# A change to a kernel

A Trainium2 kernel in raw Bass for eight cores. Each change is traced through the code before it is run; then its result is given, and at the end why.

## The inputs

From the reference program:

~~~python
D_MODEL = 1024
BATCH = 1
SEQ = 16384
DEPTH = 1
DEC_BATCH = 128
DEC_SEQ = 8
PAST_LEN = 16384
N_HEADS = 16
N_KV_HEADS = 4
HEAD_DIM = D_MODEL // N_HEADS
GROUP = N_HEADS // N_KV_HEADS
ATTN_WIDTH = N_HEADS * HEAD_DIM
KV_WIDTH = N_KV_HEADS * HEAD_DIM
WINDOW = 128
BLOCK = 128
ROPE_THETA = 10000.0
CONV_WIDTH = D_MODEL
CONV_K = 3
N_META = 16
EPS = 1e-6
NEG_INF = -1e30
IN_SIZES = (ATTN_WIDTH, KV_WIDTH, KV_WIDTH, ATTN_WIDTH,
            CONV_WIDTH, CONV_WIDTH, CONV_WIDTH, CONV_WIDTH, D_MODEL, D_MODEL)
IN_WIDTH = sum(IN_SIZES)
def setup_inputs(seed: int = 0) -> dict:
    key = jax.random.key(seed)
    ks = jax.random.split(key, 16)
    f32 = jnp.float32
    nrm = lambda k, shape, scale=1.0: jax.random.normal(k, shape, f32) * scale
    return {
        'x_prompt': nrm(ks[0], (BATCH, SEQ, D_MODEL)),
        'x_sample': nrm(ks[1], (DEC_BATCH, DEC_SEQ, D_MODEL)),
        'cache_k': nrm(ks[2], (DEPTH, DEC_BATCH, WINDOW, N_KV_HEADS, HEAD_DIM)),
        'cache_v': nrm(ks[3], (DEPTH, DEC_BATCH, WINDOW, N_KV_HEADS, HEAD_DIM)),
        'state_conv': nrm(ks[4], (DEPTH, DEC_BATCH, CONV_K - 1, CONV_WIDTH)),
        'meta_tokens': nrm(ks[5], (N_META, D_MODEL)),
        'norm_w': 1.0 + nrm(ks[6], (DEPTH, D_MODEL), 0.02),
        'w_in': nrm(ks[7], (DEPTH, D_MODEL, IN_WIDTH), D_MODEL ** -0.5),
        'q_norm_w': 1.0 + nrm(ks[8], (DEPTH, HEAD_DIM), 0.02),
        'k_norm_w': 1.0 + nrm(ks[9], (DEPTH, HEAD_DIM), 0.02),
        'sinks': nrm(ks[10], (DEPTH, N_HEADS)),
        'conv_w': nrm(ks[11], (DEPTH, CONV_K, CONV_WIDTH), CONV_K ** -0.5),
        'w_proj_a': nrm(ks[12], (DEPTH, ATTN_WIDTH, D_MODEL), ATTN_WIDTH ** -0.5),
        'w_proj_b': nrm(ks[13], (DEPTH, CONV_WIDTH, D_MODEL), CONV_WIDTH ** -0.5),
        'w_out': nrm(ks[14], (DEPTH, D_MODEL, D_MODEL), D_MODEL ** -0.5),
    }
~~~

## The kernel

This version passes the check below. Parts that the changes do not touch are left out, as marked.

~~~python
import contextlib
import itertools
import numpy as np
import concourse.bass as bass
import concourse.mybir as mybir
from concourse.bass_utils import run_bass_kernel_spmd
F32 = mybir.dt.float32
BF16 = mybir.dt.bfloat16
AF = mybir.ActivationFunctionType
ALU = mybir.AluOpType
AX = mybir.AxisListType
D = 1024
NCORES = 8
NSEQ = 16
EPS = 1e-6
PAST_LEN = 16384
N_META = 16
IN_W = 8704
OFF = {"q": 0, "k": 1024, "v": 1280, "za": 1536, "b": 2560, "c": 3584, "h": 4608,
       "zb": 5632, "ga": 6656, "gb": 7680}
SAMPLE, HALO, NU = 16, 17, 18
TOK = NU * 128
XU = [SAMPLE, HALO] + list(range(16))
NX = len(XU)
QU = [SAMPLE] + list(range(16))
QITEMS = [("kv", u) for u in XU] + [("q0", u) for u in QU] + [("q1", u) for u in QU]
NQ = len(QITEMS)
QLAG = 4
Q_WEIGHT = {"kv": 1.0, "q0": 2.0, "q1": 2.0}
TILES = [(2048, 128, 130)] + [(t * 512, 512, 512) for t in range(4)]
NB = 8 * len(TILES)
PRE_J, Q_J = 2, 7
ITEMS = [(0, 0), (0, 1), (1, 0), (1, 1)] + [(j, t) for t in range(2, 5) for j in range(PRE_J)]
ITEMS += [(j, t) for j in range(PRE_J, 8) for t in range(5)]
ITEM = {jt: k for k, jt in enumerate(ITEMS)}
K_PRE, K_Q = PRE_J * 5, Q_J * 5
KINDS = ("c", "h", "zb", "b")
STEPS = [(u, gp) for u in [SAMPLE] + list(range(16)) for gp in range(2)]
NS = len(STEPS)
NF = 2 + 32
LEAD = 3
RING = 8
Q_SMALL = 0.6
Q_FULL_TILES = (4 + Q_SMALL) * (Q_J - PRE_J) - 2.2
def fill_of(i):
    f = i + LEAD
    return f if 0 <= f < NF else None
def make_plan():
    plan = []
    due = []
    def add(*ev):
        plan.append(ev)
        for d in list(due):
            d[0] -= 1
            if d[0] <= 0:
                due.remove(d)
                plan.append(d[1])
    def conv(k, e):
        add("B", k, e)
        if k < NB and ITEMS[k][1] == 4:
            due.append([2, ("W", 4 * ITEMS[k][0] + e + RING)])
    def steps():
        for k in range(NB + 1):
            for e in range(4 if k < NB else 3):
                yield k, e
    todo = steps()
    for ch in range(4):
        plan.append(("W", ch))
    after = {(0, e): 2 + e for e in range(4)}
    for t in range(2, 5):
        k = ITEM[1, t - 1]
        for n, ke in enumerate(((k - 1, 2), (k - 1, 3), (k, 0), (k, 1))):
            after[ke] = 2 + 4 * (t - 1) + n
    add("X", 0)
    add("X", 1)
    for k, e in itertools.islice(todo, 4 * K_PRE):
        conv(k, e)
        if (k, e) in after:
            x = after[k, e]
            add("X", x)
            if x == 3:
                plan += [("W", ch) for ch in range(4, RING)]
            if x in (10, 14):
                add("L", "wq%d" % (x // 4 - 2))
    add("L", "masks")
    t, load, full = 0, 0.0, 0
    weight = [Q_WEIGHT[q[0]] for q in QITEMS] + [1.0] * QLAG
    total = sum(weight)
    for k, e in itertools.islice(todo, 4 * (K_Q - K_PRE)):
        conv(k, e)
        full += 0.25 if ITEMS[k][1] else 0.25 * Q_SMALL
        while t < NQ + QLAG and load < total * full / Q_FULL_TILES:
            add("Q", t)
            load += weight[t]
            if t == NX:
                add("L", "wq2")
            elif t == NX + 18:
                add("L", "wza1")
            elif t == NQ:
                add("L", "wza0")
            elif t == NQ + QLAG - 1:
                add("L", "cache")
            t += 1
    done, rest = 0.0, 4 * (NB - K_Q)
    for i in range(-LEAD, NS + 2):
        add("S0", i)
        add("T", i - 2)
        add("F", i)
        add("S1", i)
        if i < 0:
# ... lines 111 to 125 left out
def build_program():
    nc = bass.Bass("TRN2", target_bir_lowering=False)
    def din(name, shape):
        return nc.dram_tensor(name, shape, F32, kind="ExternalInput").ap()
    def dout(name, shape):
        return nc.dram_tensor(name, shape, F32, kind="ExternalOutput").ap()
# ... lines 132 to 159 left out
    BASE = 16512
    R1 = 145600
    R2 = R1 + 13696
    def sb(name, off, shape, dt=F32):
        return nc.alloc_sbuf_tensor_at("s_" + name, shape, dt, offset=BASE + off)
    plan = make_plan()
    with contextlib.ExitStack() as st:
        def sem(name):
            return st.enter_context(nc.semaphore("s_" + name))
        pair = [st.enter_context(nc.psum_tensor("p_pair%d" % i, [128, 2, 512], F32)) for i in range(4)]
        def bank(i):
            return pair[i // 2][:, i % 2, :]
        def bank_bf(i, n):
            return bank(i).bitcast(BF16)[:, 0:n * 128].rearrange("p (a b) -> p a b", b=128)
        def conv_bank(k, e):
            return (6, 7, 0, 1)[e] if k < K_Q else (6, 7, 6, 7)[e]
        XT_BANK, Q_BANK, QT_BANK = (4, 5), (2, 3, 5), 4
        SC, PVO, ZA_BANK, OT_BANK = pair[0], pair[1], 4, 5
        xnT = sb("xnT", 0, [128, 8, TOK], BF16)
        qT = sb("qT", 36864, [128, 8, 2176], BF16)
        obT = sb("obT", 71680, [128, 8, 2176], BF16)
        ident = sb("ident", 106496, [128, 128], BF16)
        masks = sb("masks", 106752, [128, 4, 128], BF16)
        cmask = sb("cmask", 107776, [128, 8], BF16)
        wqk = sb("wqk", 107808, [128, 2, 64])
        esink = sb("esink", 108320, [128, 16])
        esink_s = sb("esink_s", 108384, [128, 4])
        convw = sb("convw", 108416, [128, 8, 3])
        stT = sb("stT", 108512, [128, 128, 2])
        ssx = [sb("ssx%d" % i, 109536 + 32 * i, [128, 1]) for i in range(2)]
        rsx = [sb("rsx%d" % i, 109600 + 32 * i, [128, 1]) for i in range(2)]
        ssq = [sb("ssq%d" % i, 109664 + 32 * i, [128, 8]) for i in range(2)]
        rq = [sb("rq%d" % i, 109728 + 32 * i, [128, 8]) for i in range(2)]
        den = [sb("den%d" % i, 109792 + 32 * i, [128, 8]) for i in range(2)]
        cpo = sb("cpo", 109856, [128, 8, 2])
        convh = sb("convh", 109920, [128, 8, 3])
        KT = sb("KT", 110592, [128, NU, 2, 128], BF16)
        V65 = sb("V65", 119808, [128, NU, 4, 65], BF16)
        ring = [sb("ring%d" % i, 129216 + 2048 * i, [128, 8, 128], BF16) for i in range(RING)]
        xbuf = [sb("xbuf%d" % i, 80384 + 4096 * i, [128, D]) for i in range(4)]
        xnb = [sb("xnb%d" % i, 96768 + 2048 * i, [128, D], BF16) for i in range(2)]
        nwb = sb("nwb", 100864, [128, D])
        cbuf = sb("cbuf", R1, [128, 520])
        ybuf = sb("ybuf", R1 + 2080, [128, 512])
        gbuf = sb("gbuf", R1 + 4128, [128, 512])
        ubuf = [sb("ubuf%d" % i, R1 + 6176 + 2080 * i, [128, 514]) for i in range(3)]
        us = [sb("us%d" % i, R1 + 12416 + 640 * i, [128, 16, 10]) for i in range(2)]
        cso = stT
        wqkv = [sb("wqkv%d" % i, R2 + 8192 * i, [128, 8, 512], BF16) for i in range(2)]
        rot = sb("rot", R2 + 16384, [128, NU, 2, 64])
        QO = R2 + 25600
# ... lines 211 to 220 left out
        za = [sb("za%d" % i, R2 + (32896, 16384)[i], [128, 8, 256]) for i in range(2)]
        za_s = sb("za_s", 102144 if K_Q < NB else 129216 + 6 * 2048, [128, 8, 128])
        PT = [sb("PT%d" % i, R2 + 41088 + 4096 * i, [128, 2, 2, 512], BF16) for i in range(2)]
        th = sb("th", R2 + 49280, [128, 512])
# ... lines 225 to 228 left out
        sgb = [sb("sgb%d" % i, 114688 + 2048 * i, [128, 512]) for i in range(2)]
        m1 = [sb("m1_%d" % i, 118784 + 2048 * i, [128, 512]) for i in range(2)]
        m2 = [sb("m2_%d" % i, 122880 + 2048 * i, [128, 512]) for i in range(2)]
        xo = [sb("xo%d" % i, R1 + 51200 + 4096 * i, [128, D]) for i in range(3)]
        xo += [sb("xo%d" % (i + 3), 4096 * i, [128, D]) for i in range(9)]
        NXO = len(xo)
        d_nw, d_cw, d_const, d_rot, d_id, d_copy = sem("nw_full"), sem("convw_full"), sem("const_full"), sem("rot_full"), sem("id_full"), sem("copied")
        d_x = [sem("x%d_full" % i) for i in range(4)]
        d_wq = [sem("wqkv%d_full" % i) for i in range(3)]
        d_ring = [sem("ring%d_full" % i) for i in range(RING)]
        d_ck, d_mask, d_wza, d_wo = sem("cache_full"), sem("masks_full"), sem("wza_full"), sem("wo_full")
        d_kv = {15: sem("kv15_stored"), SAMPLE: sem("kv16_stored")}
        d_conv = sem("conv_stored")
        d_xo = [sem("xo%d_full" % i) for i in range(NXO)]
        d_y = [sem("y%d_stored" % i) for i in range(NXO)]
        s_xsq, s_xln, s_xrt, s_xn, s_xtr, s_xev = (sem("x_squared"), sem("x_log"), sem("x_rinv"), sem("x_normed"),
                                                   sem("x_turned"), sem("x_evicted"))
        s_qmm, s_sq, s_v, s_vf, s_ssum, s_qln, s_rq = (sem("q_mm"), sem("q_squared"), sem("v_evicted"), sem("v_f32"),
                                                       sem("q_ssum"), sem("q_log"), sem("q_rinv"))
        s_rp, s_rs, s_qn, s_kf, s_qtr, s_qev = (sem("rope_products"), sem("rope_sum"), sem("q_normed"), sem("k_f32"),
                                                sem("q_turned"), sem("q_evicted"))
        s_tab, s_ones = sem("tables_scaled"), sem("ones_done")
        s_b = [sem("%s_mm" % n) for n in KINDS]
        s_cev, s_u, s_y0, s_y1, s_y2, s_y3 = (sem("c_evicted"), sem("u_done"), sem("tap2"), sem("tap1"), sem("tap0"),
                                              sem("conv_b"))
        s_usin, s_car, s_e1, s_e2, s_sz, s_g, s_ob = (sem("state_in"), sem("carried"), sem("zb_exp"), sem("zb_log"),
                                                      sem("zb_sig"), sem("zb_gate"), sem("ob_done"))
        s_cpo, s_cso, s_half = sem("conv_p_out"), sem("conv_s_out"), sem("half_taps")
        s_es, s_sc, s_exp, s_msk, s_pv = sem("esink_done"), sem("scores"), sem("exp"), sem("masked"), sem("pv")
        s_den, s_ri, s_on, s_atr, s_gate = sem("den"), sem("den_inv"), sem("o_normed"), sem("o_turned"), sem("o_gated")
        s_za, s_th, s_zg = sem("za_mm"), sem("za_tanh"), sem("za_gate")
        s_ga, s_pa, s_gb, s_pb = sem("ga_mm"), sem("pa_mm"), sem("gb_mm"), sem("pb_mm")
        s_sa, s_sb, s_m1, s_m2, s_mix = sem("sig_a"), sem("sig_b"), sem("gated_a"), sem("gated_b"), sem("mixed")
        s_o, s_ya = sem("o_mm"), sem("y_added")
        def ucol(u):
            return slice(u * 128, (u + 1) * 128)
        def heads(ap, n):
            return ap[:, 0:n * 64].rearrange("p (h d) -> p h d", d=64)
        def halves(ap):
            return ap.rearrange("p (h t d) -> p h t d", t=2, d=32)
        def products(n):
            return tCS[n % 2][:, :, 0:n_heads(n) * 64]
        def n_heads(n):
            return 4 if QITEMS[n][0] == "kv" else 8
        def next_u(k):
            j, t = ITEMS[k]
            return ubuf[ITEM[j, t + 1] % 3]
        def n_carry(k):
            j, t = ITEMS[k]
            return len([i for i in range(ITEM[j, t - 1] + 1) if ITEMS[i][1] in (1, 2, 3)])
        def sync_program(e):
            def load_x(i):
                if i >= 4:
                    e.wait_ge(s_xn, i - 3)
                e.dma_start(out=xbuf[i % 4][:], in_=xin[XU[i] * 128:(XU[i] + 1) * 128, :]).then_inc(d_x[i % 4], 16)
            load_x(0)
            e.dma_start(out=nwb[:], in_=norm_w.unsqueeze(0).broadcast_to([128, D])).then_inc(d_nw, 16)
# ... lines 286 to 312 left out
            def load_xo(i):
                e.dma_start(out=xo[i % NXO][:], in_=xin[QU[i] * 128:(QU[i] + 1) * 128, :]).then_inc(d_xo[i % NXO], 16)
# ... lines 315 to 334 left out
        def tensor_program(e):
            e.wait_ge(d_id, 16)
            for ev in plan:
                if ev[0] == "X":
                    i = ev[1]
                    e.wait_ge(s_xn, i + 1)
                    if i >= 2:
                        e.wait_ge(s_xev, i - 1)
                    tp = bank_bf(XT_BANK[i % 2], 8)
                    for k in range(8):
                        ins = e.transpose(out=tp[:, k, :], in_=xnb[i % 2][:, k * 128:(k + 1) * 128], identity=ident[:])
                    ins.then_inc(s_xtr, 1)
                elif ev[0] == "B" and ev[1] < NB:
                    _, k, ty = ev
# ... lines 349 to 351 left out
                    if t == 0:
                        e.wait_ge(d_ring[ch % RING], 16 * (ch // RING + 1))
                    if ty == 0:
                        if k < K_PRE:
                            e.wait_ge(s_xev, 2 + 4 * t)
                        if k > 0:
                            e.wait_ge(s_cev, k)
                            if k >= K_Q:
                                e.wait_ge(s_g, k)
                    elif ty == 1:
                        if k > 0:
# ... lines 363 to 365 left out
                    elif ty == 2:
                        if k >= K_Q:
                            e.wait_ge(s_cev, k + 1)
                        elif k > 0:
                            e.wait_ge(s_g, k)
                    else:
                        if k >= K_Q:
# ... lines 373 to 381 left out
                elif ev[0] == "Q":
                    t = ev[1]
                    if t < NQ:
# ... lines 385 to 388 left out
                        if t == 0:
                            e.wait_ge(s_xev, NX)
                        if t >= 3:
                            e.wait_ge(s_rp, t - 2)
                            e.wait_ge(s_ssum, t - 2)
                            e.wait_ge(s_v, min(t - 2, NX))
                        for k in range(8):
                            ins = e.matmul(bank(Q_BANK[t % 3]), lhsT=xnT[:, k, ucol(u)], rhs=wqkv[w % 2][:, k, :],
# ... lines 397 to 407 left out
                elif ev[0] in ("S0", "S1") and 0 <= ev[1] < NS:
                    i, kb = ev[1], int(ev[0][1])
                    u, gp = STEPS[i]
                    if i == 0 and kb == 0:
                        e.wait_ge(d_ck, 32)
                        e.wait_ge(s_g, K_Q)
                        e.wait_ge(s_y3, K_Q)
                        e.wait_ge(s_qev, NQ)
                    else:
# ... lines 417 to 486 left out
            e.wait_ge(s_y3, NB)
            e.wait_ge(s_g, NB)
            e.wait_ge(s_gate, NS)
            for m in range(NB):
                j, (c0, w, _) = m // 5, TILES[m % 5]
                for ty, (s_mm, src) in enumerate(((s_ga, xnT), (s_pa, qT), (s_gb, xnT), (s_pb, obT))):
                    ch = 32 + 4 * j + ty
                    if m % 5 == 0:
                        e.wait_ge(d_ring[ch % RING], 16 * (ch // RING + 1))
                    if m >= 2:
                        if ty == 0:
# ... lines 498 to 505 left out
                    for k in range(8):
                        ins = e.matmul(o, lhsT=ring[ch % RING][:, k, :], rhs=src[:, k, c0:c0 + w],
                                       start=(k == 0), stop=(k == 7))
                    ins.then_inc(s_mm, 1)
# ... lines 510 to 512 left out
                e.wait_ge(s_mix, NB if i > 0 else NB - 4)
                for h in range(2):
                    n = 2 * i + h
                    if n >= 8:
                        e.wait_ge(s_ya, n - 7)
                    for k in range(8):
                        ins = e.matmul(bank(n % 8), lhsT=mixT[:, k, ucol(QU[i])], rhs=wo[:, k, h * 512:(h + 1) * 512],
                                       start=(k == 0), stop=(k == 7))
                    ins.then_inc(s_o, 1)
        def scalar_program(e):
            def square_x(i):
                e.wait_ge(d_x[i % 4], 16 * (i // 4 + 1))
                if i >= 2:
                    e.wait_ge(s_xtr, i - 1)
                    e.wait_ge(s_xn, i - 1)
                e.activation(out=xnb[i % 2][:], in_=xbuf[i % 4][:], func=AF.Square,
                             accum_out=ssx[i % 2][:]).then_inc(s_xsq, 1)
                e.wait_ge(s_xsq, i + 1)
                e.activation(out=rsx[i % 2][:], in_=ssx[i % 2][:], func=AF.Ln, bias=EPS, scale=1.0 / D).then_inc(s_xln, 1)
                e.wait_ge(s_xln, i + 1)
                e.activation(out=rsx[i % 2][:], in_=rsx[i % 2][:], func=AF.Exp, scale=-0.5).then_inc(s_xrt, 1)
            e.preload_act_table_set("natural_log_exp_and_others")
            square_x(0)
            square_x(1)
            for ev in plan:
                if ev[0] == "X":
                    i = ev[1]
                    e.wait_ge(s_xtr, i + 1)
                    e.copy(out=xnT[:, :, ucol(XU[i])], in_=bank_bf(XT_BANK[i % 2], 8)).then_inc(s_xev, 1)
                    if i == 1:
                        square_x(2)
                    if 1 <= i < NX - 2:
                        square_x(i + 2)
                elif ev[0] == "B" and ev[1] < NB and ev[2] == 0:
                    k = ev[1]
                    j, t = ITEMS[k]
                    wh = TILES[t][2]
# ... lines 550 to 556 left out
                        e.wait_ge(s_u, k)
                    e.wait_ge(s_b[0], k + 1)
                    e.copy(out=cbuf[:, 0:wh], in_=bank(conv_bank(k, 0))[:, 0:wh]).then_inc(s_cev, 1)
                elif ev[0] == "B" and ev[1] < NB and ev[2] == 2:
                    k = ev[1]
                    j, t = ITEMS[k]
                    w = TILES[t][1]
                    cw = convw if k < K_Q else convh
                    if k > 0:
                        e.wait_ge(s_ob, k)
                        if ITEMS[k - 1][1] in (1, 2, 3):
                            e.wait_ge(s_y2, k)
                            e.copy(out=next_u(k - 1)[:, 0:2], in_=ubuf[(k - 1) % 3][:, 512:514]).then_inc(s_car, 1)
                    z = bank(conv_bank(k, 2))[:, 0:w]
                    e.wait_ge(s_b[2], k + 1)
                    if k < K_Q:
                        e.activation(out=gbuf[:, 0:w], in_=z, func=AF.Exp, scale=-1.0).then_inc(s_e1, 1)
                        e.wait_ge(s_e1, k + 1)
                        e.activation(out=gbuf[:, 0:w], in_=gbuf[:, 0:w], func=AF.Ln, bias=1.0).then_inc(s_e2, 1)
                        e.wait_ge(s_e2, k + 1)
                    else:
                        e.activation(out=gbuf[:, 0:w], in_=z, func=AF.Tanh, scale=0.5).then_inc(s_sz, 1)
                    e.wait_ge(s_u, k + 1)
                    if k == K_Q:
                        e.wait_ge(s_half, 1)
                    if t == 0:
                        e.activation(out=ybuf[:, 0:128].rearrange("p (s t) -> p s t", t=8), in_=us[j % 2][:, :, 2:10],
                                     func=AF.Copy, scale=cw[:, j, 2:3]).then_inc(s_y0, 1)
                    else:
                        e.activation(out=ybuf[:], in_=ubuf[k % 3][:, 2:514], func=AF.Copy,
                                     scale=cw[:, j, 2:3]).then_inc(s_y0, 1)
                    if k < K_Q:
                        e.activation(out=gbuf[:, 0:w], in_=gbuf[:, 0:w], func=AF.Exp, scale=-1.0).then_inc(s_sz, 1)
                    if t == 0:
                        e.wait_ge(s_usin, j + 1)
                        e.copy(out=cso[:, 16 * j:16 * j + 16, :], in_=us[j % 2][:, :, 8:10]).then_inc(s_cso, 1)
                    elif t == 4:
                        e.copy(out=cpo[:, j, :], in_=ubuf[k % 3][:, 512:514]).then_inc(s_cpo, 1)
                elif ev[0] == "Q":
                    t = ev[1]
                    if t < NQ:
                        n = t
                        kind, u = QITEMS[n]
                        w = n_heads(n) * 64
                        acc = bank(Q_BANK[n % 3])
                        e.wait_ge(s_qmm, n + 1)
                        if n >= 2:
                            e.wait_ge(s_ssum, n - 1)
                        e.activation(out=sq[n % 2][:, 0:w], in_=acc[:, 0:w], func=AF.Square).then_inc(s_sq, 1)
                        if kind == "kv":
                            if n == 0:
                                e.wait_ge(s_ones, 1)
                            if u in (15, SAMPLE):
                                if u == 15:
                                    e.wait_ge(d_kv[SAMPLE], 32 * NSEQ)
                                e.copy(out=vf[:], in_=acc[:, 256:512]).then_inc(s_vf, 1)
# ... lines 613 to 624 left out
                    if 0 <= n < NQ:
                        nh = n_heads(n)
                        e.wait_ge(s_ssum, n + 1)
                        if n >= 2:
                            e.wait_ge(s_qn, n - 1)
                        e.activation(out=rq[n % 2][:, 0:nh], in_=ssq[n % 2][:, 0:nh], func=AF.Ln, bias=EPS,
                                     scale=1.0 / 64).then_inc(s_qln, 1)
                        e.wait_ge(s_qln, n + 1)
                        e.activation(out=rq[n % 2][:, 0:nh], in_=rq[n % 2][:, 0:nh], func=AF.Exp,
                                     scale=-0.5).then_inc(s_rq, 1)
                elif ev == ("S0", -LEAD):
                    e.preload_act_table_set("exp_and_others")
                    e.wait_ge(d_kv[15], 32)
                    e.wait_ge(d_const, 64)
                    e.activation(out=esink[:], in_=esink[:], func=AF.Exp)
                    e.activation(out=esink_s[:], in_=esink_s[:], func=AF.Exp).then_inc(s_es, 1)
                elif ev[0] in ("S0", "S1") and 0 <= ev[1] < NS:
                    i, kb = ev[1], int(ev[0][1])
# ... lines 643 to 654 left out
                elif ev[0] == "F" and fill_of(ev[1]) is not None:
                    f = fill_of(ev[1])
                    e.wait_ge(s_za, f + 1)
                    if f >= 1:
                        e.wait_ge(s_zg, f)
                    e.activation(out=th[:], in_=bank(ZA_BANK), func=AF.Tanh, scale=0.5).then_inc(s_th, 1)
            e.preload_act_table_set("sigmoid_and_others")
            e.wait_ge(s_pv, NS)
            for m in range(NB):
# ... lines 664 to 666 left out
                e.wait_ge(s_ga, m + 1)
                e.activation(out=sga[m % 2][:, 0:w], in_=bank(m % 2)[:, 0:w], func=AF.Sigmoid).then_inc(s_sa, 1)
                if m >= 2:
                    e.wait_ge(s_m2, m - 1)
                e.wait_ge(s_gb, m + 1)
                e.activation(out=sgb[m % 2][:, 0:w], in_=bank(4 + m % 2)[:, 0:w], func=AF.Sigmoid).then_inc(s_sb, 1)
        def vector_program(e):
            def norm_x(i):
                e.wait_ge(s_xrt, i + 1)
                e.scalar_tensor_tensor(out=xnb[i % 2][:], in0=xbuf[i % 4][:], scalar=rsx[i % 2][:, 0:1], in1=nwb[:],
                                       op0=ALU.mult, op1=ALU.mult).then_inc(s_xn, 1)
            def taps_of(k):
                j, t = ITEMS[k]
                if t == 0:
                    return ([us[j % 2][:, :, i:i + 8] for i in range(2)],
                            ybuf[:, 0:128].rearrange("p (s t) -> p s t", t=8))
                return [ubuf[k % 3][:, i:i + 512] for i in range(2)], ybuf[:]
# ... lines 684 to 699 left out
            def taps_w(k):
                return convw if k < K_Q else convh
            def gate_conv(k):
                j, t = ITEMS[k]
                c0, w, _ = TILES[t]
                e.wait_ge(s_y3, k + 1)
                e.wait_ge(s_g, k + 1)
                if k == K_PRE:
                    e.wait_ge(s_xtr, NX)
                elif k == ITEM[5, 0]:
                    e.wait_ge(s_rp, NX)
                elif k == ITEM[7, 1] and K_Q < NB:
                    e.wait_ge(s_gate, 2)
                e.tensor_tensor(out=obT[:, j, c0:c0 + w], in0=ybuf[:, 0:w], in1=gbuf[:, 0:w], op=ALU.mult).then_inc(s_ob, 1)
            def make_u(k):
                j, t = ITEMS[k]
# ... lines 716 to 720 left out
                if t == 0:
                    if k == 0:
                        e.wait_ge(d_cw, 32)
                        e.tensor_scalar(out=convh[:], in0=convw[:], scalar1=0.5, scalar2=None,
                                        op0=ALU.mult).then_inc(s_half, 1)
                    e.tensor_tensor(out=us[j % 2][:, :, 2:10], in0=cbuf[:, 0:128].rearrange("p (s t) -> p s t", t=8),
                                    in1=hp[:, 0:128].rearrange("p (s t) -> p s t", t=8), op=ALU.mult)
                    if k >= 2:
                        e.wait_ge(s_y2, k - 1)
                    e.tensor_tensor(out=next_u(k)[:, 0:2], in0=cbuf[:, 128:130], in1=hp[:, 128:130],
                                    op=ALU.mult).then_inc(s_u, 1)
                else:
                    e.tensor_tensor(out=ubuf[k % 3][:, 2:514], in0=cbuf[:, 0:512], in1=hp, op=ALU.mult).then_inc(s_u, 1)
            def gate_attention(n):
                u, gp = STEPS[n]
                e.wait_ge(s_atr, n + 1)
                if u == SAMPLE:
                    e.wait_ge(s_zg, 2)
                    e.tensor_tensor(
                        out=qT[:, 4 * gp:4 * gp + 4, 2048:2176].rearrange("p c (s t) -> p c s t", t=8),
                        in0=bank(OT_BANK).bitcast(BF16)[:, 0:512].rearrange("p (s c t) -> p c s t", c=4, t=8),
                        in1=za_s[:, 4 * gp:4 * gp + 4, :].rearrange("p c (s t) -> p c s t", t=8),
                        op=ALU.mult).then_inc(s_gate, 1)
                else:
                    half = u // 2
                    e.wait_ge(s_zg, 2 + 4 * half + 4)
                    zc = (u % 2) * 128
                    e.tensor_tensor(out=qT[:, 4 * gp:4 * gp + 4, ucol(u)], in0=bank_bf(OT_BANK, 4),
                                    in1=za[half % 2][:, 4 * gp:4 * gp + 4, zc:zc + 128], op=ALU.mult).then_inc(s_gate, 1)
            def gate_tile(f):
                e.wait_ge(s_th, f + 1)
# ... lines 752 to 762 left out
                e.scalar_tensor_tensor(out=dst, in0=th[:], scalar=1.0, in1=bank(ZA_BANK), op0=ALU.add,
                                       op1=ALU.mult).then_inc(s_zg, 1)
            e.wait_ge(d_nw, 16)
            norm_x(0)
            for ev in plan:
                if ev[0] == "X":
                    if ev[1] + 1 < NX:
                        i = ev[1] + 1
                        if i >= 2:
                            e.wait_ge(s_xtr, i - 1)
                        norm_x(i)
                elif ev[0] == "B":
                    k, ty = ev[1], ev[2]
                    if ty == 0 and k > 0:
# ... lines 777 to 779 left out
                        e.scalar_tensor_tensor(out=yv, in0=tap[0], scalar=taps_w(k)[:, ITEMS[k][0], 0:1], in1=yv,
                                               op0=ALU.mult, op1=ALU.add).then_inc(s_y2, 1)
                    elif ty == 1 and k > 0:
                        k -= 1
# ... lines 784 to 786 left out
                        e.tensor_tensor(out=ybuf[:, 0:w], in0=ybuf[:, 0:w], in1=bank(conv_bank(k, 3))[:, 0:w],
                                        op=ALU.mult).then_inc(s_y3, 1)
                    elif ty == 2:
                        if k > 0:
                            gate_conv(k - 1)
                        if k < NB:
                            make_u(k)
                    elif ty == 3:
                        j, t = ITEMS[k]
                        w = TILES[t][1]
                        tap, yv = taps_of(k)
                        e.wait_ge(s_y0, k + 1)
                        if t == 0:
                            e.wait_ge(s_usin, j + 1)
                        elif t >= 2:
                            e.wait_ge(s_car, n_carry(k))
                        e.scalar_tensor_tensor(out=yv, in0=tap[1], scalar=taps_w(k)[:, j, 1:2], in1=yv, op0=ALU.mult,
                                               op1=ALU.add).then_inc(s_y1, 1)
                        z = bank(conv_bank(k, 2))[:, 0:w]
                        e.wait_ge(s_sz, k + 1)
                        if k < K_Q:
                            e.tensor_tensor(out=gbuf[:, 0:w], in0=gbuf[:, 0:w], in1=z, op=ALU.mult).then_inc(s_g, 1)
                        else:
                            e.scalar_tensor_tensor(out=gbuf[:, 0:w], in0=gbuf[:, 0:w], scalar=1.0, in1=z, op0=ALU.add,
                                                   op1=ALU.mult).then_inc(s_g, 1)
                elif ev[0] == "Q":
                    t = ev[1]
                    if t == 0:
                        e.wait_ge(d_rot, 16)
                        e.wait_ge(d_const, 64)
                        e.wait_ge(s_xtr, NX)
                        e.tensor_tensor(out=tabk[:].rearrange("p u t d -> p (u t) d"),
                                        in0=rot[:].rearrange("p u t d -> p (u t) d"),
                                        in1=wqk[:, 1, :].unsqueeze(1).broadcast_to([128, 2 * NU, 64]),
                                        op=ALU.mult).then_inc(s_tab, 1)
                    elif t == NX - 3:
                        e.wait_ge(s_tab, 1)
                        v = rot[:].rearrange("p u t d -> p (u t) d")
                        e.tensor_tensor(out=v, in0=v, in1=wqk[:, 0, :].unsqueeze(1).broadcast_to([128, 2 * NU, 64]),
                                        op=ALU.mult).then_inc(s_tab, 1)
                    n = t - 1
                    if 0 <= n < NQ:
# ... lines 829 to 832 left out
                        e.tensor_reduce(out=ssq[n % 2][:, 0:nh], in_=heads(sq[n % 2], nh), axis=AX.X,
                                        op=ALU.add).then_inc(s_ssum, 1)
                    n = t - 2
                    if 0 <= n < NQ:
# ... lines 837 to 840 left out
                        e.tensor_tensor(out=halves(qr[n % 3][:, 0:n_heads(n) * 64]), in0=halves(pr[:, 0, :]),
                                        in1=halves(pr[:, 1, :])[:, :, ::-1, :], op=ALU.add).then_inc(s_rs, 1)
                    n = t - 1
                    if 0 <= n < NQ:
                        kind, u = QITEMS[n]
                        nh = n_heads(n)
                        if kind == "kv":
                            e.wait_ge(s_v, n + 1)
                            if n == 0:
                                e.wait_ge(s_tab, 1)
                        elif n == NX:
                            e.wait_ge(s_tab, 2)
                        if n >= 2:
                            e.wait_ge(s_rs, n - 1)
                        tb = (tabk if kind == "kv" else rot)[:, u, :, :]
                        e.tensor_tensor(out=products(n).rearrange("p t (h d) -> p t h d", d=64),
                                        in0=heads(bank(Q_BANK[n % 3]), nh).unsqueeze(1).broadcast_to([128, 2, nh, 64]),
                                        in1=tb.unsqueeze(2).broadcast_to([128, 2, nh, 64]),
                                        op=ALU.mult).then_inc(s_rp, 1)
                    n = t - 3
                    if 0 <= n < NQ:
# ... lines 862 to 868 left out
                        if kind == "kv" and u in (15, SAMPLE):
                            if u == 15:
                                e.wait_ge(d_kv[SAMPLE], 32 * NSEQ)
                            e.tensor_tensor(out=heads(kf, 4), in0=heads(qr[n % 3], 4), in1=r, op=ALU.mult).then_inc(s_kf, 1)
                            e.wait_ge(s_kf, 1 if u == SAMPLE else 2)
                            e.tensor_copy(out=qb[n % 2][:, 0:256], in_=kf[:]).then_inc(s_qn, 1)
                        else:
                            e.tensor_tensor(out=heads(qb[n % 2], nh), in0=heads(qr[n % 3], nh), in1=r,
                                            op=ALU.mult).then_inc(s_qn, 1)
                elif ev[0] == "S0":
                    i = ev[1]
# ... lines 880 to 888 left out
                elif ev[0] == "PV" and 0 <= ev[1] < NS:
# ... lines 890 to 896 left out
                    e.scalar_tensor_tensor(out=dn, in0=es, scalar=2.0, in1=o[:, :, :, 64], op0=ALU.mult,
                                           op1=ALU.add).then_inc(s_den, 1)
                    e.wait_ge(s_den, n + 1)
                    e.reciprocal(out=den[n % 2][:], in_=den[n % 2][:]).then_inc(s_ri, 1)
# ... lines 901 to 903 left out
                    e.tensor_tensor(out=onb[n % 2][:].rearrange("p c (g d) -> p g c d", d=64), in0=o[:, :, :, 0:64],
                                    in1=dn.unsqueeze(3).broadcast_to([128, 2, 4, 64]), op=ALU.mult).then_inc(s_on, 1)
            for m in range(NB):
                j, (c0, w, _) = m // 5, TILES[m % 5]
# ... lines 908 to 910 left out
                if m >= 2:
                    e.wait_ge(s_mix, m - 1)
                e.tensor_tensor(out=m1[b][:, 0:w], in0=sga[b][:, 0:w], in1=bank(2 + b)[:, 0:w], op=ALU.mult).then_inc(s_m1, 1)
                e.wait_ge(s_sb, m + 1)
                e.wait_ge(s_pb, m + 1)
                e.tensor_tensor(out=m2[b][:, 0:w], in0=sgb[b][:, 0:w], in1=bank(6 + b)[:, 0:w], op=ALU.mult).then_inc(s_m2, 1)
                e.wait_ge(s_m1, m + 1)
                e.wait_ge(s_m2, m + 1)
                e.tensor_tensor(out=mixT[:, j, c0:c0 + w], in0=m1[b][:, 0:w], in1=m2[b][:, 0:w], op=ALU.add).then_inc(s_mix, 1)
            for i in range(17):
                e.wait_ge(d_xo[i % NXO], 16 * (i // NXO + 1))
                for h in range(2):
                    n = 2 * i + h
                    xv = xo[i % NXO][:, h * 512:(h + 1) * 512]
                    e.wait_ge(s_o, n + 1)
                    e.tensor_tensor(out=xv, in0=bank(n % 8), in1=xv, op=ALU.add).then_inc(s_ya, 1)
        def gpsimd_program(e):
            def load_w(ch):
                old = ch - RING
                if 0 <= old < 32:
                    e.wait_ge(s_b[old % 4], ITEM[old // 4, 4] + 1)
                elif old >= 32:
                    e.wait_ge((s_ga, s_pa, s_gb, s_pb)[old % 4], 5 * ((old - 32) // 4 + 1))
                if ch in (38, 39) and K_Q == NB:
                    e.wait_ge(s_gate, 2)
                if ch < 4:
                    if ch >= 2:
                        e.wait_ge(s_xn, 1)
                elif ch < RING:
                    e.wait_ge(s_xn, 4)
                src = wb_d[ch] if ch < 32 else wg_d[ch - 32]
                e.dma_start(out=ring[ch % RING][:].rearrange("p k n -> p (k n)"), in_=src).then_inc(d_ring[ch % RING], 16)
            def load_wq(i):
                if i == 2:
                    e.wait_ge(s_qmm, NX)
                else:
                    e.wait_ge(s_xn, (10, 14)[i])
                for h in range(2):
                    e.dma_start(out=wqkv[i % 2][:, 4 * h:4 * h + 4, :],
                                in_=wq_d[i, :, 4 * h:4 * h + 4, :]).then_inc(d_wq[i], 16)
            def load_wza(i):
                e.dma_start(out=wza[i][:].rearrange("p k n -> p (k n)"), in_=wza_d[i]).then_inc(d_wza, 16)
            e.dma_start(out=ident[:], in_=ident_d).then_inc(d_id, 16)
            e.memset(V65[:, :, :, 64:65], 2.0).then_inc(s_ones, 1)
            for ev in plan:
                if ev[0] == "W":
                    load_w(ev[1])
                elif ev[0] == "L" and ev[1][0:2] == "wq":
                    load_wq(int(ev[1][2]))
                elif ev == ("L", "masks"):
                    e.dma_start(out=masks[:], in_=masks_d).then_inc(d_mask, 16)
                    e.dma_start(out=cmask[:], in_=cmask_d).then_inc(d_mask, 16)
                elif ev == ("L", "wza1"):
                    e.wait_ge(s_qmm, NX + 17)
                    for i in range(4, 8):
                        load_wza(i)
                elif ev == ("L", "wza0"):
                    e.wait_ge(s_qmm, NQ)
                    for i in range(4):
                        load_wza(i)
                elif ev == ("L", "cache"):
                    e.wait_ge(s_rs, NQ)
                    e.dma_start(out=ckT[:], in_=ckt_d).then_inc(d_ck, 16)
# ... lines 974 to 984 left out
def _rot(pos):
    inv = np.power(np.float32(10000.0), -np.arange(32, dtype=np.float32) * np.float32(2.0 / 64)).astype(np.float32)
    ang = (pos.reshape(-1, 1).astype(np.float32) * inv[None, :]).astype(np.float32)
    c = np.cos(ang.astype(np.float64)).astype(np.float32)
    s = np.sin(ang.astype(np.float64)).astype(np.float32)
    tab = np.stack([np.concatenate([c, c], 1), np.concatenate([s, -s], 1)], 1)
    return np.ascontiguousarray(tab.reshape(NU, 128, 2, 64).transpose(1, 0, 2, 3))
def _halo_order():
    return np.concatenate([[126, 127], np.arange(126)])
# ... lines 994 to 1013 left out
def _chunks(w, cols):
    w = w[:, cols].reshape(8, 128, len(cols) // 128, 128)
    return np.ascontiguousarray(w.transpose(2, 1, 0, 3)).reshape(-1, 128, 1024)
def _wide(w):
    return np.ascontiguousarray(w.reshape(8, 128, -1).transpose(1, 0, 2))
_PROGRAM = None
# ... lines 1020 to 1069 left out
def kernel(**inputs):
    global _PROGRAM
    in_maps = make_in_maps(**inputs)
    if _PROGRAM is None:
        _PROGRAM = build_program()
# ... lines 1075 to 1088 left out
~~~

## The check

Each version is built for the chip and then run in the instruction-level simulator with its race detector on. The run must end, and the outputs must be finite and agree with the reference within bounds. A version can fail by a data race, a semaphore race, a deadlock, NaN or inf, wrong values, a read of memory that it has not written, or a refusal by the build. The simulator fills memory that was never written with NaN and refuses most reads of bytes that still belong to an earlier tile.

## Change 1, to the kernel above

~~~diff
--- before.py
+++ after.py
@@ -191,6 +191,7 @@
         ssq = [sb("ssq%d" % i, 109664 + 32 * i, [128, 8]) for i in range(2)]
         rq = [sb("rq%d" % i, 109728 + 32 * i, [128, 8]) for i in range(2)]
         den = [sb("den%d" % i, 109792 + 32 * i, [128, 8]) for i in range(2)]
+        mhalf = sb("mhalf", 110016, [128, 1])
         cpo = sb("cpo", 109856, [128, 8, 2])
         convh = sb("convh", 109920, [128, 8, 3])
         KT = sb("KT", 110592, [128, NU, 2, 128], BF16)
@@ -241,13 +242,13 @@
         d_conv = sem("conv_stored")
         d_xo = [sem("xo%d_full" % i) for i in range(NXO)]
         d_y = [sem("y%d_stored" % i) for i in range(NXO)]
-        s_xsq, s_xln, s_xrt, s_xn, s_xtr, s_xev = (sem("x_squared"), sem("x_log"), sem("x_rinv"), sem("x_normed"),
+        s_xsq, s_xln, s_xrt, s_xn, s_xtr, s_xev = (sem("x_squared"), sem("x_mean"), sem("x_rinv"), sem("x_normed"),
                                                    sem("x_turned"), sem("x_evicted"))
         s_qmm, s_sq, s_v, s_vf, s_ssum, s_qln, s_rq = (sem("q_mm"), sem("q_squared"), sem("v_evicted"), sem("v_f32"),
                                                        sem("q_ssum"), sem("q_log"), sem("q_rinv"))
         s_rp, s_rs, s_qn, s_kf, s_qtr, s_qev = (sem("rope_products"), sem("rope_sum"), sem("q_normed"), sem("k_f32"),
                                                 sem("q_turned"), sem("q_evicted"))
-        s_tab, s_ones = sem("tables_scaled"), sem("ones_done")
+        s_tab, s_ones, s_mh = sem("tables_scaled"), sem("ones_done"), sem("minus_half")
         s_b = [sem("%s_mm" % n) for n in KINDS]
         s_cev, s_u, s_y0, s_y1, s_y2, s_y3 = (sem("c_evicted"), sem("u_done"), sem("tap2"), sem("tap1"), sem("tap0"),
                                               sem("conv_b"))
@@ -525,13 +526,10 @@
                 if i >= 2:
                     e.wait_ge(s_xtr, i - 1)
                     e.wait_ge(s_xn, i - 1)
-                e.activation(out=xnb[i % 2][:], in_=xbuf[i % 4][:], func=AF.Square,
+                    e.wait_ge(s_xrt, i - 1)
+                e.activation(out=xnb[i % 2][:], in_=xbuf[i % 4][:], func=AF.Square, scale=1.0 / 32,
                              accum_out=ssx[i % 2][:]).then_inc(s_xsq, 1)
-                e.wait_ge(s_xsq, i + 1)
-                e.activation(out=rsx[i % 2][:], in_=ssx[i % 2][:], func=AF.Ln, bias=EPS, scale=1.0 / D).then_inc(s_xln, 1)
-                e.wait_ge(s_xln, i + 1)
-                e.activation(out=rsx[i % 2][:], in_=rsx[i % 2][:], func=AF.Exp, scale=-0.5).then_inc(s_xrt, 1)
-            e.preload_act_table_set("natural_log_exp_and_others")
+            e.preload_act_table_set("silu_and_others")
             square_x(0)
             square_x(1)
             for ev in plan:
@@ -569,11 +567,13 @@
                             e.copy(out=next_u(k - 1)[:, 0:2], in_=ubuf[(k - 1) % 3][:, 512:514]).then_inc(s_car, 1)
                     z = bank(conv_bank(k, 2))[:, 0:w]
                     e.wait_ge(s_b[2], k + 1)
-                    if k < K_Q:
+                    if k < K_PRE:
+                        e.activation(out=gbuf[:, 0:w], in_=z, func=AF.Silu).then_inc(s_g, 1)
+                    elif k < K_Q:
                         e.activation(out=gbuf[:, 0:w], in_=z, func=AF.Exp, scale=-1.0).then_inc(s_e1, 1)
-                        e.wait_ge(s_e1, k + 1)
+                        e.wait_ge(s_e1, k - K_PRE + 1)
                         e.activation(out=gbuf[:, 0:w], in_=gbuf[:, 0:w], func=AF.Ln, bias=1.0).then_inc(s_e2, 1)
-                        e.wait_ge(s_e2, k + 1)
+                        e.wait_ge(s_e2, k - K_PRE + 1)
                     else:
                         e.activation(out=gbuf[:, 0:w], in_=z, func=AF.Tanh, scale=0.5).then_inc(s_sz, 1)
                     e.wait_ge(s_u, k + 1)
@@ -585,7 +585,7 @@
                     else:
                         e.activation(out=ybuf[:], in_=ubuf[k % 3][:, 2:514], func=AF.Copy,
                                      scale=cw[:, j, 2:3]).then_inc(s_y0, 1)
-                    if k < K_Q:
+                    if K_PRE <= k < K_Q:
                         e.activation(out=gbuf[:, 0:w], in_=gbuf[:, 0:w], func=AF.Exp, scale=-1.0).then_inc(s_sz, 1)
                     if t == 0:
                         e.wait_ge(s_usin, j + 1)
@@ -594,6 +594,8 @@
                         e.copy(out=cpo[:, j, :], in_=ubuf[k % 3][:, 512:514]).then_inc(s_cpo, 1)
                 elif ev[0] == "Q":
                     t = ev[1]
+                    if t == 0:
+                        e.preload_act_table_set("natural_log_exp_and_others")
                     if t < NQ:
                         n = t
                         kind, u = QITEMS[n]
@@ -803,10 +805,11 @@
                         e.scalar_tensor_tensor(out=yv, in0=tap[1], scalar=taps_w(k)[:, j, 1:2], in1=yv, op0=ALU.mult,
                                                op1=ALU.add).then_inc(s_y1, 1)
                         z = bank(conv_bank(k, 2))[:, 0:w]
-                        e.wait_ge(s_sz, k + 1)
-                        if k < K_Q:
+                        if k >= K_PRE:
+                            e.wait_ge(s_sz, k - K_PRE + 1)
+                        if K_PRE <= k < K_Q:
                             e.tensor_tensor(out=gbuf[:, 0:w], in0=gbuf[:, 0:w], in1=z, op=ALU.mult).then_inc(s_g, 1)
-                        else:
+                        elif k >= K_Q:
                             e.scalar_tensor_tensor(out=gbuf[:, 0:w], in0=gbuf[:, 0:w], scalar=1.0, in1=z, op0=ALU.add,
                                                    op1=ALU.mult).then_inc(s_g, 1)
                 elif ev[0] == "Q":
@@ -950,11 +953,28 @@
                                 in_=wq_d[i, :, 4 * h:4 * h + 4, :]).then_inc(d_wq[i], 16)
             def load_wza(i):
                 e.dma_start(out=wza[i][:].rearrange("p k n -> p (k n)"), in_=wza_d[i]).then_inc(d_wza, 16)
+            def root_x(i):
+                e.wait_ge(s_xsq, i + 1)
+                if i >= 2:
+                    e.wait_ge(s_xn, i - 1)
+                e.tensor_scalar(out=rsx[i % 2][:], in0=ssx[i % 2][:], scalar1=1.0, scalar2=EPS, op0=ALU.mult,
+                                op1=ALU.add).then_inc(s_xln, 1)
+                e.wait_ge(s_xln, i + 1)
+                e.tensor_tensor(out=rsx[i % 2][:], in0=rsx[i % 2][:], in1=mhalf[:], op=ALU.pow).then_inc(s_xrt, 1)
+            e.memset(mhalf[:], -0.5).then_inc(s_mh, 1)
+            e.wait_ge(s_mh, 1)
             e.dma_start(out=ident[:], in_=ident_d).then_inc(d_id, 16)
             e.memset(V65[:, :, :, 64:65], 2.0).then_inc(s_ones, 1)
             for ev in plan:
                 if ev[0] == "W":
                     load_w(ev[1])
+                elif ev[0] == "X":
+                    if ev[1] <= 1:
+                        root_x(ev[1])
+                    if ev[1] == 1:
+                        root_x(2)
+                    if 1 <= ev[1] < NX - 2:
+                        root_x(ev[1] + 2)
                 elif ev[0] == "L" and ev[1][0:2] == "wq":
                     load_wq(int(ev[1][2]))
                 elif ev == ("L", "masks"):
~~~

### Trace

Step 1. The hunks in diff order.
- `mhalf`: a new [128, 1] fp32 tensor at offset 110016.
- The semaphore `s_xln` gets a new name string, and a new semaphore `s_mh` appears.
- `square_x` (ScalarE): gains `wait_ge(s_xrt, i - 1)` for i >= 2 and `scale=1.0 / 32`. It loses the `Ln` and `Exp` with their increments of `s_xln` and `s_xrt`. The preloaded set becomes `silu_and_others`.
- ScalarE conv gate: for k < K_PRE one `Silu` into `gbuf` increments `s_g`. For K_PRE <= k < K_Q the waits on `s_e1` and `s_e2` are rebased by K_PRE.
- The second `Exp` (`s_sz`) is limited to K_PRE <= k < K_Q.
- At Q 0 ScalarE preloads the ln/exp set.
- VectorE, B ty 3: the `s_sz` wait is rebased and the multiply is skipped for k < K_PRE.
- GpSimd: new `root_x`, a memset of `mhalf`, a wait on `s_mh`, and an "X" branch in the plan loop.

Step 2. Space for `mhalf`. `convh` starts at 109920 and holds 8*3*4 = 96 bytes, so it ends at 110016. `mhalf` takes 110016 to 110020, and `KT` starts at 110592. No printed allocation overlaps it. Its only writer is `e.memset(mhalf[:], -0.5).then_inc(s_mh, 1)`, and `e.wait_ge(s_mh, 1)` follows before any `pow`, so the bytes are written before the first read.

Step 3. Arithmetic of the new norm. Square with scale 1/32 sums x²/1024 over D = 1024 elements, which is the mean. `root_x` adds EPS and raises to -0.5. This equals the removed `Exp(-0.5 * Ln(ss/D + EPS))`. The values agree.

Step 4. Is the reuse of `ssx` and `rsx` ordered across engines? Take i = 2. ScalarE overwrites `ssx[0]` after `s_xrt >= 1`. That increment is on the `pow` of i = 0, issued behind `wait_ge(s_xln, 1)`, so the read of `ssx[0]` has completed. GpSimd overwrites `rsx[0]` after `s_xn >= 1`, when `norm_x(0)` has read it. The `pow` reads `rsx` after its own `s_xln` wait. At i = 17 the same waits stand at 16. These accesses are ordered.

Step 5. Gate counts, with K_PRE = 10 and K_Q = 35. For k = 0 to 9 `s_g` comes from ScalarE, values 1 to 10. At k = 10 `s_e1`, `s_e2` and `s_sz` each reach 1, and the waits ask k - 10 + 1 = 1. VectorE then brings `s_g` to 11. At k = 34 `s_sz` is 25. At k = 35 the Tanh makes it 26 and VectorE asks 26. Last, at k = 39, it asks 30. The counts match.

Can the two producers of `s_g` mix? VectorE's increment for k = 10 needs `s_sz >= 1`. That comes from ScalarE after waits on values computed later in its strict FIFO than the `Silu` of k = 9, and ScalarE's `wait_ge(s_ob, 10)` at k = 10 needs `gate_conv(9)`, which waits `s_g >= 10`. The line `e.wait_ge(s_ob, k)` separates them. It also protects `gbuf` from overwrite before `gate_conv` has read it.

Step 6. PSUM for the conv gate. In the first ten items bank 0 (e = 2) is read only by the `Silu`. TensorE, for ty 2, waits `e.wait_ge(s_g, k)`, which now fires when that `Silu` completes. VectorE no longer reads `z` there, since both branches require k >= K_PRE. The bank is free when rewritten.

Step 7. Do the new GpSimd events run in an order that its own waits can satisfy? `make_plan` begins with `for ch in range(4): plan.append(("W", ch))`, and only later `add("X", 0)` and `add("X", 1)`. The GpSimd program walks this plan in order.

Before the loop it issues the memset of `mhalf`, the wait on `s_mh`, the `ident` DMA and the `V65` memset. None of these calls `root_x`.

First trip: ("W", 0). `old` is -8, so neither branch waits. ch < 4 and ch < 2, so the DMA goes out. ("W", 1) does the same.

Third trip: ("W", 2). `if ch < 4: if ch >= 2: e.wait_ge(s_xn, 1)`. The GpSimd sequencer stands here until `s_xn` is at least 1.

Step 8. Who raises `s_xn` from 0? Its producer is `norm_x` on VectorE, and the first call is `norm_x(0)` ahead of the loop. That function opens with `e.wait_ge(s_xrt, i + 1)`, which is `s_xrt >= 1`.

Who raises `s_xrt` from 0? The diff removes the ScalarE `Exp` that ended with `.then_inc(s_xrt, 1)`. The remaining printed increment is the `pow` in `root_x`, on GpSimd. `root_x(0)` is called at `ev[0] == "X"` with `ev[1] == 0`, the fifth plan event, behind ("W", 2) and ("W", 3) on the same in-order program.

The cycle is closed: GpSimd at ("W", 2) waits for `s_xn`, VectorE at `norm_x(0)` waits for `s_xrt`, and the increment of `s_xrt` sits behind the GpSimd wait.

Step 9. Could an unseen line break it? The printed GpSimd text runs unbroken from `load_w` to the start of the cache event, and the plan's head is printed too. Lines left out of `gpsimd_program` come after these events. A left-out part of `sync_program` could hold an increment of `s_xn` or `s_xrt`, but nothing printed suggests one.

In the passing kernel ScalarE computed the root without depending on GpSimd, so the wait in ("W", 2) was satisfied by the other queues. Moving the root to GpSimd is what ties it.

Step 10. How far do the others get? ScalarE finishes `square_x(0)` and `square_x(1)` and then waits `s_xtr >= 1` at X 0. TensorE waits `s_xn >= 1` at its X 0. `load_x(4)` needs `s_xn >= 1`. All queues stop. The accesses made before that point are the x loads, the squares, the weight loads of chunks 0 and 1, the memsets and `ident`. They touch separate buffers, apart from `xbuf`, which `square_x` reads behind `d_x`.

Step 11. Later GpSimd waits, briefly. ("W", 4) to ("W", 7) ask `s_xn >= 4` after X 3, when `root_x(5)` has been passed. `wq0` asks 10 after X 10, and `wq1` asks 14 after X 14. These would be satisfiable, so the fault lies only in chunks 2 and 3.

Step 12. Operand legality. GpSimd touches only SBUF in `root_x`. The Trainium skill does not say whether `pow` is available in a GpSimd `tensor_tensor`, nor whether a set named `silu_and_others` exists, although it lists Silu as a function. Both remain small chances of a refusal by the build.

Step 13. Weighing. The cycle of steps 7 and 8 holds on every schedule and is met at the start of the run, before any gate or attention work. A refusal of the `pow` or of the set name is only possible. The forecast is a deadlock.

Verdict before the run: it deadlocks (chance of passing: 2 in 100).

### Result

The version deadlocked.

~~~text
DeadlockException: Deadlock detected!
simulate(): machine quiescent with 5 timeline(s) still parked — deadlock:
  Core 0: DVE waits for PL, PL waits for DVE.
  Core 0: DVE is stuck at I-8136 (EventSemaphore, just before kernel.py:678): s_x_rinv (Sem154) is 0 and must be >= 1. PL I-10507 (TensorTensor, kernel.py:963) would add 1, but comes 7 instructions after I-10500, where PL is stuck; 17 more instructions would add to it.
  Core 0: PL is stuck at I-10500 (EventSemaphore, just before kernel.py:945): s_x_normed (Sem155) is 0 and must be >= 1. DVE I-8137 (TensorScalarPtr, kernel.py:678) would add 1, but comes 1 instruction after I-8136, where DVE is stuck; 17 more instructions would add to it.
  Core 0: ACT is stuck at I-6428 (EventSemaphore, just before kernel.py:539): s_x_turned (Sem156) is 0 and must be >= 1. PE I-349 (Matmult, kernel.py:346) would add 1, but comes 8 instructions after I-341, where PE is stuck; 17 more instructions would add to it.
  Core 0: SP is stuck at I-154 (EventSemaphore, just before kernel.py:284): s_x_normed (Sem155) is 0 and must be >= 1. DVE I-8137 (TensorScalarPtr, kernel.py:678) would add 1, but comes 1 instruction after I-8136, where DVE is stuck; 17 more instructions would add to it.
  Core 0: PE is stuck at I-341 (EventSemaphore, just before kernel.py:346): s_x_normed (Sem155) is 0 and must be >= 1. DVE I-8137 (TensorScalarPtr, kernel.py:678) would add 1, but comes 1 instruction after I-8136, where DVE is stuck; 17 more instructions would add to it.
~~~

## Trying a fix

Steps 7 and 8 already found it. PL I-10500 before line 945 is the `s_xn` wait of ("W", 2), with `s_x_normed` at 0. DVE I-8136 before line 678 needs `s_x_rinv`, whose first increment, PL I-10507 at line 963, stands seven instructions behind that wait.

~~~diff
--- before.py
+++ after.py
@@ -968,9 +968,10 @@
             for ev in plan:
                 if ev[0] == "W":
+                    if ev[1] == 2:
+                        root_x(0)
                     load_w(ev[1])
                 elif ev[0] == "X":
-                    if ev[1] <= 1:
-                        root_x(ev[1])
                     if ev[1] == 1:
+                        root_x(1)
                         root_x(2)
                     if 1 <= ev[1] < NX - 2:
~~~

`root_x(0)` needs only `s_xsq >= 1`, which `square_x(0)` gives, so `norm_x(0)` can satisfy the wait of chunk 2. Each root is still computed once, in order, and chunks 4 to 7 ask 4 after `root_x(3)` at X 1. The counts of `s_xln` and `s_xrt` stay. The remaining risks are the first execution of `pow`, the `Silu` path, and a left-out GpSimd event that a later `root_x` might hold back. A pass is more likely. Chance of passing: 80 in 100.

The patched version passed the check.

The run confirms that `root_x(0)` ahead of chunk 2 removes the deadlock, and that the roots and the `Silu` path give values within bounds in the simulator; the patched version was not run on a chip. This cures the fault. It adds no order for chunks 2 and 3, whose `s_xn` wait already needed that root, and gives up nothing of the change. Calling `root_x(0)` ahead of the plan loop is another place, but it would also hold back chunks 0 and 1.

## Why change 1 failed

The deciding rule comes from the code and the message: a wait holds everything behind it in one engine's program. In the passing kernel the wait of chunk 2 was safe because ScalarE raised `s_xrt` without GpSimd. A chip would hang too (not run); the Trainium skill's page on debugging hangs names unsatisfiable semaphore waits as a cause.

The trace in hindsight. Steps 7 and 8 decided it and hold. Step 10's list of the accesses made before the stop is incomplete: it omits the load of `norm_w` into `nwb`, which the sync program issues right after `load_x(0)`. That buffer is separate, so the forecast is unaffected. Step 10's parked places for ScalarE, TensorE and `load_x(4)` match the message.

Step 9 leaned on left-out lines of `sync_program`; the message settles that, listing `pow` as the next increment of `s_x_rinv`. Step 12's doubts about `pow` and the set name are settled for the build and the simulator, since the failing version was simulated and the patched version passed with both. On a chip, not run.

To carry over. When a computation moves to another engine, walk that engine's program from its first instruction, and check that no wait ahead of the moved increment depends, through other engines, on that increment.
